# A change to a kernel

A Trainium2 kernel in Tile for eight cores. Each change is traced through the code before it is run; then its result is given, and at the end why.

## The inputs

From the reference program:

~~~python
D_MODEL = 1024
BATCH = 1
SEQ = 512
DEPTH = 1
EPS = 1e-6
SGU_CHUNK = 128
SGU_GROUPS = 8
SGU_WIDTH = D_MODEL
SGU_GROUP_DIM = SGU_WIDTH // SGU_GROUPS
GLA_HEADS = 4
GLA_DK = D_MODEL // 2
GLA_DV = D_MODEL
GLA_HEAD_DK = GLA_DK // GLA_HEADS
GLA_HEAD_DV = GLA_DV // GLA_HEADS
GLA_LOWRANK = 16
GLA_GATE_NORMALIZER = 16.0
GLA_CHUNK = 64
D_FF = -(-(8 * D_MODEL) // (3 * 256)) * 256
IN_SIZES = (SGU_WIDTH, SGU_WIDTH, GLA_DK, GLA_DK, GLA_DV, GLA_DV, GLA_LOWRANK, D_MODEL, D_MODEL)
IN_COLS = 2 * SGU_WIDTH + 2 * GLA_DK + 2 * GLA_DV + GLA_LOWRANK + 2 * D_MODEL
kernel_name = "hybrid_gmlp_gla_gated_merge"
_drawn_inputs = setup_float32
def setup_float32(seed: int = 0) -> dict:
    key = jax.random.key(0)
    ks = jax.random.split(key, 24)
    L = DEPTH
    nrm = jax.random.normal
    def dense(k, fan_in, fan_out):
        return nrm(k, (L, fan_in, fan_out), jnp.float32) * fan_in ** -0.5
    def gain(k, d):
        return 1.0 + 0.05 * nrm(k, (L, d), jnp.float32)
    return {
        "x": nrm(ks[0], (BATCH, SEQ, D_MODEL), jnp.float32),
        "norm1_w": gain(ks[1], D_MODEL),
        "w_in": dense(ks[2], D_MODEL, IN_COLS),
        "b_in": 0.02 * nrm(ks[3], (L, IN_COLS), jnp.float32),
        "sgu_ln_w": gain(ks[4], SGU_WIDTH),
        "sgu_ln_b": 0.02 * nrm(ks[5], (L, SGU_WIDTH), jnp.float32),
        "sgu_w": 0.5 * SGU_CHUNK ** -0.5 * nrm(ks[6], (L, SGU_GROUPS, SGU_CHUNK, SGU_CHUNK), jnp.float32),
        "sgu_b": 1.0 + 0.1 * nrm(ks[7], (L, SGU_GROUPS, SGU_CHUNK), jnp.float32),
        "w_gk2": dense(ks[8], GLA_LOWRANK, GLA_DK),
        "b_gk": 0.1 * nrm(ks[9], (L, GLA_DK), jnp.float32),
        "gla_norm_w": gain(ks[10], GLA_HEAD_DV),
        "w_branch_a": dense(ks[11], SGU_WIDTH, D_MODEL),
        "w_branch_b": dense(ks[12], GLA_DV, D_MODEL),
        "w_out": dense(ks[13], D_MODEL, D_MODEL),
        "norm2_w": gain(ks[14], D_MODEL),
        "w_ffn_gate": dense(ks[15], D_MODEL, D_FF),
        "w_ffn_up": dense(ks[16], D_MODEL, D_FF),
        "w_ffn_down": dense(ks[17], D_FF, D_MODEL),
        "final_norm_w": 1.0 + 0.05 * nrm(ks[18], (D_MODEL,), jnp.float32),
    }
def setup_float32(seed=0):
    import zlib
    import numpy as np
    out = dict(_drawn_inputs(seed))
    spreads = {}
    factors = {'b_in': 3.514,
     'sgu_ln_w': 8.0,
     'sgu_ln_b': 38.011,
     'b_gk': 4.032,
     'gla_norm_w': 3.379,
     'sgu_b': 2.785,
     'norm2_w': 2.834}
    for name, (base, spread) in spreads.items():
        noise = np.random.default_rng([zlib.crc32(name.encode()), seed]).standard_normal(out[name].shape)
        drawn = base * np.exp(spread * noise) if base else spread * noise
        out[name] = __import__('jax').numpy.asarray(drawn.astype(out[name].dtype))
    for name, factor in factors.items():
        out[name] = (out[name] * factor).astype(out[name].dtype)
    return out
def setup_inputs():
    return {k: jnp.asarray(v).astype(jnp.bfloat16) for k, v in setup_float32(0).items()}
~~~

## The kernel

This version passes the check below. Lines that stand in the diff are not repeated here, as marked.

~~~python
import numpy as np
import ml_dtypes
import concourse.bass as bass
from concourse import mybir
BF = mybir.dt.bfloat16
F32 = mybir.dt.float32
U8 = mybir.dt.uint8
AF = mybir.ActivationFunctionType
ALU = mybir.AluOpType
AX = mybir.AxisListType
ALL = ("core_a", "core_b", "hbm")
EPS = 1e-6
U0, V0, Q0, K0, VG0, R0, GL0, GA0, GB0 = 0, 1024, 2048, 2560, 3072, 4096, 5120, 5136, 6160
FJ = ((0, 128), (1, 128), (2, 96))
def input_shard_spec():
    return {
        "sgu_ln_w": (None, ALL),
        "sgu_ln_b": (None, ALL),
        "sgu_w": (None, ALL, None, None),
        "sgu_b": (None, ALL, None),
        "w_gk2": (None, None, ("core_a", "core_b")),
        "b_gk": (None, ("core_a", "core_b")),
        "gla_norm_w": (None, "hbm"),
        "w_branch_a": (None, None, ALL),
        "w_branch_b": (None, None, ALL),
        "w_out": (None, None, ALL),
        "norm2_w": (None, ALL),
        "w_ffn_gate": (None, None, ALL),
        "w_ffn_up": (None, None, ALL),
        "w_ffn_down": (None, None, ALL),
        "final_norm_w": (ALL,),
    }
def _table(nc):
    s = np.arange(128)[:, None]
    t = np.arange(128)[None, :]
    ident = np.eye(128, dtype=np.float32)
    caus = (s <= t).astype(np.float32)
    low = (s <= 63).astype(np.float32)
    cols = np.concatenate([low, np.ones_like(low), 1 - low, np.zeros_like(low)], axis=1)
    bf = np.concatenate([ident, caus, caus - low, cols], axis=1).astype(ml_dtypes.bfloat16)
    raw = np.concatenate([np.ascontiguousarray(bf).view(np.uint8), caus.astype(np.uint8)], axis=1)
    return nc.inline_tensor(np.ascontiguousarray(raw), name="tab"), bf.shape[1]
def kernel(tc, ins, outs):
    nc = tc.nc
    out = outs[0]
    tab_d, nbf = _table(nc)
    x = ins["x"][0]
    w_in = ins["w_in"][0]
    b_in = ins["b_in"]
    pe, act, dve, g, sp = nc.tensor, nc.scalar, nc.vector, nc.gpsimd, nc.sync
    with (
        tc.sbuf_pool(name="sb", bufs=1) as sb,
        tc.psum_pool(name="ps", bufs=8) as pp,
    ):
        def ps(shape=(128, 512), dtype=F32):
            return pp.tile(list(shape), dtype, name="ps")
        def sbt(shape, dtype, name):
            return sb.tile(list(shape), dtype, name=name)
        stat_all = sbt([128, 8, 8], F32, "stat_all")
        ya_all = [sbt([128, 8, 256], BF, f"ya_all{i}") for i in range(2)]
        ssq_all = [sbt([128, 8, 2], F32, f"ssq_all{i}") for i in range(2)]
        yb_all = [sbt([128, 8, 256], BF, f"yb_all{i}") for i in range(2)]
        mg_all = [sbt([128, 8, 256], BF, f"mg_all{i}") for i in range(2)]
# ... lines 64 to 82 stand in the diff
            dve.memset(wz[:], 0.0)
            mhalf = sbt([128, 4], F32, "mhalf")
            dve.memset(mhalf[:], -0.5)
            one1 = sbt([128, 1], F32, "one1")
            dve.memset(one1[:], 1.0)
            x_sb = sbt([128, 4, 1024], BF, "x_sb")
            tab = sbt([128, 2 * nbf + 128], U8, "tab")
            rowA = sbt([8, 128], BF, "rowA")
            wgk2 = sbt([16, 128], BF, "wgk2")
            growr = sbt([1, 128], BF, "growr")
            glrow = sbt([1, 16], BF, "glrow")
# ... lines 94 to 136 stand in the diff
            win(wu[:], own + U0)
            fence(wq[:])
            win(wr[:], own + R0)
            fence(wvg[:])
            win(wga[:], own + GA0)
            fence(wu[:])
            win(wgb[:], own + GB0)
            prev = [wga, wgb]
            def bulk(dst, src, tile):
                fence(prev[0][:] if prev[0] is not wd else prev[0][:96])
                sp.dma_start(dst, src)
                prev.pop(0)
                prev.append(tile)
            xc = sbt([128, 4, 128], BF, "xc")
            wd = sbt([128, 8, 3, 128], BF, "wd")
            wg_ = sbt([128, 8, 352], BF, "wg_")
            wup = sbt([128, 8, 352], BF, "wup")
            wf = sbt([128, 128], BF, "wf")
            bulk(wa[:], ins["w_branch_a"][0].rearrange("(k p) c -> p k c", p=128), wa)
            bulk(wb[:], ins["w_branch_b"][0].rearrange("(k p) c -> p k c", p=128), wb)
            bulk(xc[:], x[:, bass.ds(own, 128)].rearrange("(t p) c -> p t c", p=128), xc)
            bulk(wo[:], ins["w_out"][0].rearrange("(k p) c -> p k c", p=128), wo)
            bulk(wg_[:], ins["w_ffn_gate"][0].rearrange("(k p) c -> p k c", p=128), wg_)
            bulk(wup[:], ins["w_ffn_up"][0].rearrange("(k p) c -> p k c", p=128), wup)
            wdv = ins["w_ffn_down"][0].rearrange("(r f) c -> f r c", r=8)
            for j, m in FJ:
                bulk(wd[:m, :, j, :], wdv[j * 128:j * 128 + m], wd)
            sp.dma_start(wf[:], ins["final_norm_w"].rearrange("(o c) -> o c", o=1).broadcast_to([128, 128]))
            bfv = tab[:, 0:2 * nbf].bitcast(BF)
# ... lines 166 to 172 stand in the diff
            pw1 = ps((128, 8), BF)
            pe.transpose(pw1[:], rowA[:], ident[0:8, 0:8])
            w1 = sbt([128, 8], F32, "w1")
            dve.tensor_copy(w1[:], pw1[:])
            xnT = sbt([128, 8, 512], BF, "xnT")
            ss = sbt([128, 4], F32, "ss")
            ss2 = sbt([128, 4], F32, "ss2")
            rs = sbt([128, 4], F32, "rs")
            junkA = sbt([128, 1024], BF, "junkA")
            junkD = sbt([128, 1024], BF, "junkD")
            def sq(t, eng):
                if eng == "A":
                    act.activation(junkA[:], x_sb[:, t, :], AF.Square, accum_out=ss[:, t:t + 1])
# ... lines 186 to 207 stand in the diff
                pe.matmul(psv[:, 0:128], lhsT=ones[0:1, :], rhs=brow, start=False, stop=extra is None)
                if extra is not None:
                    pe.matmul(psv[:, 128:144], lhsT=ones[0:1, :], rhs=extra, start=False, stop=True)
            def colmaj(pst, w, i, ks=range(8)):
                for k in ks:
                    pe.matmul(pst[:, 0:256], lhsT=w[:, k, :], rhs=xnT[:, k, i * 256:i * 256 + 256], start=(k == 0), stop=(k == 7))
            gl = sbt([128, 4, 16], BF, "gl")
            glT = sbt([16, 4, 128], BF, "glT")
            pv = [None] * 2
            def vtile(t):
                if t % 2 == 0:
# ... lines 219 to 225 stand in the diff
                if t == 0:
                    pgl[0] = ps((16, 4, 128), BF)
                pe.transpose(pgl[0][:, t, :], gl[:, t, :], ident)
                dve.tensor_copy(glT[:, t, :], pgl[0][:, t, :])
            def zt(t):
                if t == 0:
                    pz[0] = ps((128, 4, 128))
                pe.matmul(pz[0][:, t, :], lhsT=glT[:, t, :], rhs=wgk2[:], start=True, stop=False)
                pe.matmul(pz[0][:, t, :], lhsT=ones[0:1, :], rhs=growr[:], start=False, stop=True)
# ... lines 235 to 258 stand in the diff
            zt(2)
            colmaj(pk[0], wkk, 0, range(4, 8))
            zt(3)
            spl = sbt([128, 4, 128], BF, "spl")
            act.activation(spl[:], pz[0][:], AF.Softplus, scale=-1.0)
            pbc = ps((128, 12), BF)
            pe.transpose(pbc[:], rowB[:], ident[0:12, 0:12])
            bco = sbt([128, 12], F32, "bco")
            dve.tensor_copy(bco[:], pbc[:])
            bhalf = sbt([128, 12], F32, "bhalf")
            dve.tensor_scalar(bhalf[:], pbc[:], 0.5, None, ALU.mult)
            nwh = sbt([128, 1], F32, "nwh")
            dve.tensor_scalar(nwh[:], pbc[:, 9:10], 8.0, None, ALU.mult)
            CU, CR, CGA, CGB, CQ, CK, CN2, CLN = 0, 4, 5, 6, 7, 8, 10, 11
            pk[1] = ps((128, 256))
            colmaj(pk[1], wkk, 1)
            kb = sbt([128, 512], BF, "kb")
            qb = sbt([128, 512], BF, "qb")
            for i in range(2):
                dve.tensor_scalar(kb[:, i * 256:i * 256 + 256], pk[i][:], bco[:, CK:CK + 1], None, ALU.add)
            pct = ps((128, 4, 128))
            pcs = ps((128, 4, 4))
            for t in range(4):
                pe.matmul(pct[:, t, :], lhsT=spl[:, t, :], rhs=tri, start=True, stop=True)
                pe.matmul(pcs[:, t, 0:3], lhsT=spl[:, t, :], rhs=cols, start=True, stop=True)
            eb = sbt([128, 512], BF, "eb")
            enb = sbt([128, 512], BF, "enb")
            es = sbt([128, 4, 3], F32, "es")
            pctf = pct[:].rearrange("p t c -> p (t c)")
            H = (slice(0, 256), slice(256, 512))
            act.activation(es[:], pcs[:, :, 0:3], AF.Exp, scale=-1.0 / 16)
            act.activation(enb[:, H[0]], pctf[:, H[0]], AF.Exp, scale=1.0 / 16)
# ... lines 291 to 362 stand in the diff
            S1 = sbt([128, 128], F32, "S1")
# ... lines 364 to 379 stand in the diff
            ssr = [sbt([128, 2], F32, f"ssr{i}") for i in range(2)]
            def omat(i):
                po[i] = ps((128, 256))
                for t2 in range(2):
                    t = 2 * i + t2
                    pe.matmul(po[i][:, t2 * 128:t2 * 128 + 128], lhsT=vg[:, t, :], rhs=sc[:, t, :], start=True, stop=(t == 0))
                    if t:
                        pe.matmul(po[i][:, t2 * 128:t2 * 128 + 128], lhsT=sm[:, t - 1, :], rhs=qdec[:, t * 128:t * 128 + 128], start=False, stop=True)
                act.activation(osq[:, H[i]], po[i][:], AF.Square)
            def ssq(i):
                pss = ps((128, 2))
                for t2 in range(2):
                    pe.matmul(pss[:, t2:t2 + 1], lhsT=osq[:, (2 * i + t2) * 128:(2 * i + t2 + 1) * 128], rhs=ones[:, 0:1], start=True, stop=True)
                dve.tensor_copy(ssr[i][:], pss[:])
                gather(ssq_all[i][:], ssr[i][:])
            thr = sbt([128, 512], BF, "thr")
            rb = sbt([128, 512], BF, "rb")
            sr = sbt([128, 512], BF, "sr")
            def rhalf(i):
# ... lines 399 to 405 stand in the diff
            th = {4: sbt([128, 512], BF, "th4"), 5: sbt([128, 512], BF, "th5")}
            def gate(j, w, i):
                c = CGA if j == 4 else CGB
# ... lines 409 to 415 stand in the diff
            var = sbt([128, 4], F32, "var")
            rv = sbt([128, 4], F32, "rv")
            rv2 = sbt([128, 4], F32, "rv2")
            ln = sbt([128, 4, 128], BF, "ln")
            dve.tensor_reduce(smm[:], stat_all[:].rearrange("p r s -> p s r"), AX.X, ALU.add)
            dve.tensor_scalar(mu[:], smm[:], 1.0 / 1024, None, ALU.mult)
            dve.tensor_tensor(m2[:], mu[:, 0:4], mu[:, 0:4], ALU.mult)
            dve.tensor_tensor(var[:], mu[:, 4:8], m2[:], ALU.subtract)
# ... lines 424 to 512 stand in the diff
            rh = [sbt([128, 256], F32, f"rh{i}") for i in range(2)]
            def hrstd_a(i):
# ... lines 515 to 522 stand in the diff
                    dve.tensor_scalar(dgn[:], ident, hrs[:, t2:t2 + 1], 32.0, ALU.mult, ALU.mult)
                    dgs.append(dgn)
                return dgs
            def hrstd_b(i, dgs):
                prh = ps((128, 256))
                for t2 in range(2):
                    pe.matmul(prh[:, t2 * 128:(t2 + 1) * 128], lhsT=ones[:], rhs=dgs[t2][:], start=True, stop=True)
                dve.tensor_copy(rh[i][:], prh[:])
            def ffn_mm(i, j, m, w):
                p = ps((128, 256))
# ... lines 533 to 538 stand in the diff
                sg_ = sbt([128, 256], BF, f"sg{i}{j}")
                act.activation(sg_[:m], gs[:m], AF.Silu)
                us = sbt([128, 256], BF, f"us{i}{j}")
# ... lines 542 to 592 stand in the diff
                if t:
                    final(t - 1)
            final(3)
~~~

## The check

Each version is built for the chip and then run in the instruction-level simulator with its race detector on. The run must end, and the outputs must be finite and agree with the reference within bounds. A version can fail by a data race, a semaphore race, a deadlock, NaN or inf, wrong values, a read of memory that it has not written, or a refusal by the build. The simulator fills memory that was never written with NaN and refuses most reads of bytes that still belong to an earlier tile. Tile gives a tile its slot at its first write; tiles of one tag take their slots in the order in which the code first writes them, while other ready work may be reordered; a deadlock over slots is found when the kernel is built.

## Change 1, to the kernel above

~~~diff
--- before.py
+++ after.py
@@ -64,19 +64,24 @@
         h_all = [sbt([128, 8, 256], BF, f"h_all{i}") for i in range(2)]
         hs_all = [sbt([128, 8, 2], F32, f"hs_all{i}") for i in range(2)]
         act_all = [[sbt([m, 8, 256], BF, f"act_all{i}{j}") for j, m in FJ] for i in range(2)]
-        fin_all = [sbt([128, 8, 65], F32, f"fin_all{t}") for t in range(4)]
+        fin_all = [sbt([128, 8, 66], F32, f"fin_all{t}") for t in range(4)]
         shared = [stat_all, *ya_all, *ssq_all, *yb_all, *mg_all, *h_all, *hs_all, *act_all[0], *act_all[1], *fin_all]
-        NS = len(shared)
+        NS = 25
         with (
             tc.collective(replica_groups=[list(range(8))], shared_outs=[a[:] for a in shared], sems=NS) as cc,
             tc.manual_schedule(),
         ):
             nsem = [0]
+            def send(dst, src, sem=None):
+                if sem is None:
+                    sem = cc.sems[nsem[0]]
+                    nsem[0] += 1
+                return sem, cc.remote_dma_broadcast_einops(dst, src, remote_sem=sem, repeat="R p f -> S p R f")
             def gather(dst, src):
-                sem = cc.sems[nsem[0]]
-                nsem[0] += 1
-                inc = cc.remote_dma_broadcast_einops(dst, src, remote_sem=sem, repeat="R p f -> S p R f")
+                sem, inc = send(dst, src)
                 cc.wait_inc(sem, inc, acquire=[dst])
+            def powneg(dst, src, add, n):
+                g.scalar_tensor_tensor(dst, src, add, mhalf[:, 0:n], ALU.add, ALU.pow)
             ones = sbt([128, 128], BF, "ones")
             dve.memset(ones[:], 1.0)
             wz = sbt([128, 512], BF, "wz")
@@ -94,43 +99,41 @@
             wsg = sbt([128, 128], BF, "wsg")
             bsg = sbt([1, 128], BF, "bsg")
             lnbr = sbt([1, 128], BF, "lnbr")
+            wv = sbt([128, 8, 144], BF, "wv")
+            wkk, wq, wvg, wu, wr, wga, wgb, wa, wb, wo = (
+                sbt([128, 8, 128], BF, n) for n in ("wkk", "wq", "wvg", "wu", "wr", "wga", "wgb", "wa", "wb", "wo"))
             sp.dma_start(x_sb[:, 0, :], x[0:128, :])
             act.dma_start(tab[:], tab_d[:, :])
-            act.dma_start(x_sb[:, 1, :], x[128:256, :])
+            sp.dma_start(x_sb[:, 1, :], x[128:256, :])
             act.dma_start(rowA[:], ins["norm1_w"][0].rearrange("(k p) -> k p", p=128))
-            sp.dma_start(x_sb[:, 2, :], x[256:384, :])
+            act.dma_start(x_sb[:, 2, :], x[256:384, :])
+            sp.dma_start(wv[:, :, 128:144], w_in[:, GL0:GL0 + 16].rearrange("(k p) c -> p k c", p=128))
+            act.dma_start(x_sb[:, 3, :], x[384:512, :])
             pid = sp.partition_id()
             pidg = g.partition_id()
             pidv = dve.partition_id()
             own = pid * 128
             owng = pidg * 128
-            def wload(name, off, n=128):
-                w = sbt([128, 8, n], BF, name)
-                return w
-            wv = sbt([128, 8, 144], BF, "wv")
-            wkk, wq, wvg, wu, wr, wga, wgb, wa, wb, wo = (
-                sbt([128, 8, 128], BF, n) for n in ("wkk", "wq", "wvg", "wu", "wr", "wga", "wgb", "wa", "wb", "wo"))
             def win(dst, off, n=128):
                 sp.dma_start(dst, w_in[:, bass.ds(off, n)].rearrange("(k p) c -> p k c", p=128))
             win(wv[:, :, 0:128], own + V0)
-            sp.dma_start(wv[:, :, 128:144], w_in[:, GL0:GL0 + 16].rearrange("(k p) c -> p k c", p=128))
-            act.dma_start(x_sb[:, 3, :], x[384:512, :])
-            for d, s_ in ((wgk2, ins["w_gk2"][0]), (growr, ins["b_gk"][:, :]), (glrow, b_in[:, GL0:GL0 + 16]),
-                          (wsg, ins["sgu_w"][0, 0]), (bsg, ins["sgu_b"][0]), (lnbr, ins["sgu_ln_b"][:, :])):
-                act.dma_start(d[:], s_)
+            sp.dma_start(wgk2[:], ins["w_gk2"][0])
+            sp.dma_start(growr[:], ins["b_gk"][:, :])
             rowsv = sbt([1, 4, 128], BF, "rowsv")
             g.dma_start(rowsv[:], b_in[:, 0:4096].rearrange("o (j c) -> o j c", c=1024)[:, :, bass.ds(owng, 128)])
+            g.dma_start(glrow[:], b_in[:, GL0:GL0 + 16])
             rowB = sbt([12, 128], BF, "rowB")
-            g.dma_start(rowB[0:5, :], b_in[0, 0:5120].rearrange("(j c) -> j c", c=1024)[:, bass.ds(owng, 128)])
-            g.dma_start(rowB[5:7, :], b_in[0, 5136:7184].rearrange("(j c) -> j c", c=1024)[:, bass.ds(owng, 128)])
             g.dma_start(rowB[7:9, :], b_in[0, 2048:3072].rearrange("(j c) -> j c", c=512)[:, bass.ds((pidg // 2) * 128, 128)])
-            g.dma_start(rowB[9:10, :], ins["gla_norm_w"][:, :])
-            g.dma_start(rowB[10:11, :], ins["norm2_w"][:, :])
-            g.dma_start(rowB[11:12, :], ins["sgu_ln_w"][:, :])
+            def rowb_rest():
+                g.dma_start(rowB[0:5, :], b_in[0, 0:5120].rearrange("(j c) -> j c", c=1024)[:, bass.ds(owng, 128)])
+                g.dma_start(rowB[5:7, :], b_in[0, 5136:7184].rearrange("(j c) -> j c", c=1024)[:, bass.ds(owng, 128)])
             def fence(ap):
                 sp.keepalive_nop([sp.lower_ap(ap)])
             win(wkk[:], (pid // 2) * 128 + K0)
             win(wq[:], (pid // 2) * 128 + Q0)
+            for d, s_ in ((rowB[9:10, :], ins["gla_norm_w"][:, :]), (rowB[10:11, :], ins["norm2_w"][:, :]), (rowB[11:12, :], ins["sgu_ln_w"][:, :]),
+                          (wsg[:], ins["sgu_w"][0, 0]), (bsg[:], ins["sgu_b"][0]), (lnbr[:], ins["sgu_ln_b"][:, :])):
+                sp.dma_start(d, s_)
             fence(wv[:])
             win(wvg[:], own + VG0)
             fence(wkk[:])
@@ -166,7 +169,7 @@
             ident, caus, tri, cols = bfv[:, 0:128], bfv[:, 128:256], bfv[:, 256:384], bfv[:, 384:387]
             mask = tab[:, 2 * nbf:2 * nbf + 128]
             warm = ps()
-            for _ in range(8):
+            for _ in range(10):
                 pe.matmul(warm[:], lhsT=wz[:, 0:128], rhs=wz[:], start=True, stop=True)
             dsp = sbt([128, 1], F32, "dsp")
             act.activation(dsp[:], one1[:], AF.Softplus)
@@ -186,22 +189,25 @@
                 else:
                     dve.scalar_tensor_tensor(junkD[:], x_sb[:, t, :], 1.0, x_sb[:, t, :], ALU.mult, ALU.mult, accum_out=ss[:, t:t + 1])
             def rstd(t):
-                g.tensor_scalar(ss2[:, t:t + 1], ss[:, t:t + 1], 1024 * EPS, None, ALU.add)
-                g.tensor_tensor(rs[:, t:t + 1], ss2[:, t:t + 1], mhalf[:, 0:1], ALU.pow)
-            def tpose(t):
+                powneg(rs[:, t:t + 1], ss[:, t:t + 1], 1024 * EPS, 1)
+            def diag(t):
                 dg = sbt([128, 128], BF, f"dg{t}")
                 dve.tensor_scalar(dg[:], ident, rs[:, t:t + 1], 32.0, ALU.mult, ALU.mult)
+                return dg
+            def tmm(t, dg, hh):
+                pt = ps((128, 4, 128))
+                for k4 in range(4):
+                    k = hh * 4 + k4
+                    pe.matmul(pt[:, k4, :], lhsT=x_sb[:, t, k * 128:(k + 1) * 128], rhs=dg[:], start=True, stop=True)
+                return pt
+            def tev(t, pt, hh, eng):
                 sl = slice(t * 128, t * 128 + 128)
-                for hh in range(2):
-                    pt = ps((128, 4, 128))
+                if eng == "D":
+                    dve.tensor_tensor(xnT[:, 4 * hh:4 * hh + 4, sl], pt[:], w1[:, 4 * hh:4 * hh + 4].unsqueeze(2).broadcast_to([128, 4, 128]), ALU.mult)
+                else:
                     for k4 in range(4):
-                        k = hh * 4 + k4
-                        pe.matmul(pt[:, k4, :], lhsT=x_sb[:, t, k * 128:(k + 1) * 128], rhs=dg[:], start=True, stop=True)
-                    if hh == 0:
-                        dve.tensor_tensor(xnT[:, 0:4, sl], pt[:], w1[:, 0:4].unsqueeze(2).broadcast_to([128, 4, 128]), ALU.mult)
-                    else:
-                        for k4 in range(4):
-                            act.activation(xnT[:, 4 + k4, sl], pt[:, k4, :], AF.Copy, scale=w1[:, 4 + k4:5 + k4])
+                        k = 4 * hh + k4
+                        act.activation(xnT[:, k, sl], pt[:, k4, :], AF.Copy, scale=w1[:, k:k + 1])
             def tokmaj(psv, t, w, n, brow, extra=None):
                 for k in range(8):
                     pe.matmul(psv, lhsT=xnT[:, k, t * 128:(t + 1) * 128], rhs=w[:, k, :n], start=(k == 0), stop=False)
@@ -219,7 +225,8 @@
                     pv[t // 2] = ps((128, 2, 144))
                 p = pv[t // 2]
                 tokmaj(p[:, t % 2, :], t, wv, 144, rowsv[:, 1, :], glrow[:])
-                dve.tensor_copy(gl[:, t, :], p[:, t % 2, 128:144])
+            def vget(t):
+                dve.tensor_copy(gl[:, t, :], pv[t // 2][:, t % 2, 128:144])
             pgl = [None]
             pz = [None]
             def glt(t):
@@ -235,24 +242,41 @@
             sq(0, "A")
             rstd(0)
             sq(1, "D")
+            rowb_rest()
             rstd(1)
-            tpose(0)
+            d0 = diag(0)
+            p0 = [tmm(0, d0, 0), tmm(0, d0, 1)]
+            tev(0, p0[0], 0, "D")
             sq(2, "A")
             rstd(2)
-            tpose(1)
-            sq(3, "D")
+            d1 = diag(1)
+            tev(0, p0[1], 1, "D")
+            p1 = [tmm(1, d1, 0), tmm(1, d1, 1)]
+            sq(3, "A")
             rstd(3)
+            tev(1, p1[0], 0, "A")
+            d2 = diag(2)
+            tev(1, p1[1], 1, "D")
             vtile(0)
-            tpose(2)
+            p2 = [tmm(2, d2, 0), tmm(2, d2, 1)]
+            d3 = diag(3)
+            tev(2, p2[0], 0, "D")
+            tev(2, p2[1], 1, "A")
             vtile(1)
+            p3 = [tmm(3, d3, 0), tmm(3, d3, 1)]
+            tev(3, p3[0], 0, "D")
+            tev(3, p3[1], 1, "D")
+            vget(0)
             glt(0)
-            tpose(3)
             vtile(2)
+            vget(1)
             glt(1)
             zt(0)
             vtile(3)
+            vget(2)
             glt(2)
             zt(1)
+            vget(3)
             pk = [ps((128, 256)), None]
             colmaj(pk[0], wkk, 0, range(0, 4))
             glt(3)
@@ -291,72 +315,48 @@
             act.activation(eb[:, H[0]], pctf[:, H[0]], AF.Exp, scale=-1.0 / 16)
             act.activation(enb[:, H[1]], pctf[:, H[1]], AF.Exp, scale=1.0 / 16)
             act.activation(eb[:, H[1]], pctf[:, H[1]], AF.Exp, scale=-1.0 / 16)
-            pwt = ps((128, 128), BF)
-            pe.transpose(pwt[:], wsg[:], ident)
-            wT = sbt([128, 128], BF, "wT")
-            dve.tensor_tensor(wT[:], pwt[:], caus, ALU.mult)
-            pq = [ps((128, 256)), ps((128, 256))]
-            colmaj(pq[0], wq, 0)
-            dve.tensor_scalar(qb[:, H[0]], pq[0][:], bco[:, CQ:CQ + 1], None, ALU.add)
-            prow = ps((1, 128))
-            pe.matmul(prow[:], lhsT=ones[:, 0:1], rhs=wT[:], start=True, stop=True)
-            rsw = sbt([1, 128], BF, "rsw")
-            dve.tensor_copy(rsw[:], prow[:])
-            colmaj(pq[1], wq, 1)
-            dve.tensor_scalar(qb[:, H[1]], pq[1][:], bco[:, CQ:CQ + 1], None, ALU.add)
-            pbt = ps((128, 128))
-            pe.matmul(pbt[:], lhsT=lnbr[:], rhs=rsw[:], start=True, stop=False)
-            pe.matmul(pbt[:], lhsT=ones[0:1, :], rhs=bsg[:], start=False, stop=True)
-            btile = sbt([128, 128], F32, "btile")
-            dve.tensor_copy(btile[:], pbt[:])
             kdec = sbt([128, 512], BF, "kdec")
             qdec = sbt([128, 512], BF, "qdec")
             sc = sbt([128, 4, 128], BF, "sc")
             g.memset(sc[:], 0.0)
-            for i in range(2):
-                dve.tensor_tensor(kdec[:, H[i]], kb[:, H[i]], enb[:, H[i]], ALU.mult)
-                dve.tensor_tensor(qdec[:, H[i]], qb[:, H[i]], eb[:, H[i]], ALU.mult)
             gv = sbt([128, 4, 128], BF, "gv")
             st = sbt([128, 2, 4], F32, "st")
             jv = sbt([128, 128], BF, "jv")
-            for t in range(4):
-                act.activation(gv[:, t, :], pv[t // 2][:, t % 2, 0:128], AF.Gelu_apprx_tanh, accum_out=st[:, 0, t:t + 1])
-                dve.scalar_tensor_tensor(jv[:], gv[:, t, :], 1.0, gv[:, t, :], ALU.mult, ALU.mult, accum_out=st[:, 1, t:t + 1])
-            gather(stat_all[:], st[:].rearrange("p a b -> p (a b)"))
             vg = sbt([128, 4, 128], BF, "vg")
             keT = sbt([128, 3, 128], BF, "keT")
+            def qhalf(i):
+                pq = ps((128, 256))
+                colmaj(pq, wq, i)
+                dve.tensor_scalar(qb[:, H[i]], pq[:], bco[:, CQ:CQ + 1], None, ALU.add)
+            def decay(i):
+                dve.tensor_tensor(kdec[:, H[i]], kb[:, H[i]], enb[:, H[i]], ALU.mult)
+                dve.tensor_tensor(qdec[:, H[i]], qb[:, H[i]], eb[:, H[i]], ALU.mult)
+            def gelv(t):
+                act.activation(gv[:, t, :], pv[t // 2][:, t % 2, 0:128], AF.Gelu_apprx_tanh, accum_out=st[:, 0, t:t + 1])
+            def gsq(t):
+                act.activation(jv[:], gv[:, t, :], AF.Square, accum_out=st[:, 1, t:t + 1])
             pke = [None]
-            def vgh(i):
+            def vgmm(i):
                 pvg = ps((128, 2, 128))
                 for t2 in range(2):
                     tokmaj(pvg[:, t2, :], 2 * i + t2, wvg, 128, rowsv[:, 3, :])
+                return pvg
+            def vgev(i, pvg):
                 act.activation(vg[:, 2 * i:2 * i + 2, :], pvg[:], AF.Copy)
-            def scores(i):
+            def scmm(i):
                 psc = ps((128, 2, 128))
                 for t2 in range(2):
                     sl = slice((2 * i + t2) * 128, (2 * i + t2) * 128 + 128)
                     pe.matmul(psc[:, t2, :], lhsT=kdec[:, sl], rhs=qdec[:, sl], start=True, stop=True)
+                return psc
+            def scev(i, psc):
                 dve.copy_predicated(sc[:, 2 * i:2 * i + 2, :], mask.unsqueeze(1).broadcast_to([128, 2, 128]), psc[:])
             def ketr(t):
-                if t == 0:
-                    pke[0] = ps((128, 3, 128), BF)
                 pe.transpose(pke[0][:, t, :], kdec[:, t * 128:(t + 1) * 128], ident)
-            vgh(0)
-            scores(0)
-            ketr(0)
-            ketr(1)
-            dve.tensor_copy(keT[:, 0:2, :], pke[0][:, 0:2, :])
-            vgh(1)
-            scores(1)
-            ketr(2)
-            dve.tensor_copy(keT[:, 2, :], pke[0][:, 2, :])
-            pu = [ps((128, 256)), ps((128, 256))]
-            gu = sbt([128, 512], BF, "gu")
-            colmaj(pu[0], wu, 0)
-            act.activation(gu[:, H[0]], pu[0][:], AF.Gelu_apprx_tanh, bias=bco[:, CU:CU + 1])
-            pU = ps((128, 3, 128))
-            for n in range(3):
-                pe.matmul(pU[:, n, :], lhsT=keT[:, n, :], rhs=vg[:, n, :], start=True, stop=True)
+            pU = [None] * 3
+            def umm(n):
+                pU[n] = ps((128, 128))
+                pe.matmul(pU[n][:], lhsT=keT[:, n, :], rhs=vg[:, n, :], start=True, stop=True)
             E = lambda n, c: es[:, n, c:c + 1]
             sm = sbt([128, 3, 128], BF, "sm")
             S0 = sbt([128, 128], F32, "S0")
@@ -364,16 +364,48 @@
             S2 = sbt([128, 128], F32, "S2")
             T1 = sbt([128, 128], F32, "T1")
             T2 = sbt([128, 128], F32, "T2")
-            dve.tensor_scalar(sm[:, 0, :], pU[:, 0, :], E(0, 2), E(1, 0), ALU.mult, ALU.mult)
-            dve.tensor_scalar(S0[:], pU[:, 0, :], E(0, 2), None, ALU.mult)
-            dve.tensor_scalar(T1[:], pU[:, 1, :], E(1, 2), None, ALU.mult)
-            dve.tensor_scalar(T2[:], pU[:, 2, :], E(2, 2), None, ALU.mult)
+            gu = sbt([128, 512], BF, "gu")
+            def uhalf(i):
+                pu = ps((128, 256))
+                colmaj(pu, wu, i)
+                act.activation(gu[:, H[i]], pu[:], AF.Gelu_apprx_tanh, bias=bco[:, CU:CU + 1])
+            qhalf(0)
+            decay(0)
+            qhalf(1)
+            decay(1)
+            for t in range(2):
+                gelv(t)
+            v0 = vgmm(0)
+            vgev(0, v0)
+            sc0 = scmm(0)
+            pke[0] = ps((128, 3, 128), BF)
+            ketr(0)
+            ketr(1)
+            dve.tensor_copy(keT[:, 0:2, :], pke[0][:, 0:2, :])
+            scev(0, sc0)
+            for t in range(2, 4):
+                gelv(t)
+            for t in range(4):
+                gsq(t)
+            gather(stat_all[:], st[:].rearrange("p a b -> p (a b)"))
+            v1 = vgmm(1)
+            vgev(1, v1)
+            umm(0)
+            dve.tensor_scalar(sm[:, 0, :], pU[0][:], E(0, 2), E(1, 0), ALU.mult, ALU.mult)
+            sc1 = scmm(1)
+            ketr(2)
+            dve.tensor_copy(keT[:, 2, :], pke[0][:, 2, :])
+            scev(1, sc1)
+            umm(1)
+            umm(2)
+            dve.tensor_scalar(S0[:], pU[0][:], E(0, 2), None, ALU.mult)
+            act.activation(T1[:], pU[1][:], AF.Copy, scale=E(1, 2))
+            act.activation(T2[:], pU[2][:], AF.Copy, scale=E(2, 2))
+            uhalf(0)
             dve.scalar_tensor_tensor(S1[:], S0[:], E(1, 1), T1[:], ALU.mult, ALU.add)
             dve.tensor_scalar(sm[:, 1, :], S1[:], E(2, 0), None, ALU.mult)
             dve.scalar_tensor_tensor(S2[:], S1[:], E(2, 1), T2[:], ALU.mult, ALU.add)
             dve.tensor_scalar(sm[:, 2, :], S2[:], E(3, 0), None, ALU.mult)
-            colmaj(pu[1], wu, 1)
-            act.activation(gu[:, H[1]], pu[1][:], AF.Gelu_apprx_tanh, bias=bco[:, CU:CU + 1])
             po = [None] * 2
             osq = sbt([128, 512], BF, "osq")
             og = [sbt([128, 256], BF, f"og{i}") for i in range(2)]
@@ -399,7 +431,7 @@
                 pr = ps((128, 256))
                 colmaj(pr, wr, i)
                 act.activation(thr[:, H[i]], pr[:], AF.Tanh, bias=bhalf[:, CR:CR + 1], scale=0.5)
-                dve.tensor_scalar(rb[:, H[i]], pr[:], bco[:, CR:CR + 1], None, ALU.add)
+                act.activation(rb[:, H[i]], pr[:], AF.Identity, bias=bco[:, CR:CR + 1])
                 dve.scalar_tensor_tensor(sr[:, H[i]], thr[:, H[i]], 1.0, rb[:, H[i]], ALU.add, ALU.mult)
             def ogate(i):
                 dve.scalar_tensor_tensor(og[i][:], po[i][:], nwh[:], sr[:, H[i]], ALU.mult, ALU.mult)
@@ -409,7 +441,37 @@
                 pg = ps((128, 256))
                 colmaj(pg, w, i)
                 act.activation(th[j][:, H[i]], pg[:], AF.Tanh, bias=bhalf[:, c:c + 1], scale=0.5)
+            wT = sbt([128, 128], BF, "wT")
+            rsw = sbt([1, 128], BF, "rsw")
+            btile = sbt([128, 128], F32, "btile")
+            id2 = sbt([128, 128], BF, "id2")
+            g.tensor_scalar(id2[:], ident, 2.0, None, ALU.mult)
+            hp = (pidv // 2) * 2
+            yb = [sbt([128, 128], BF, f"yb{t}") for t in range(4)]
+            def ybhalf_a(i):
+                s1 = sbt([128, 2], F32, f"sp{i}")
+                rp = sbt([128, 2], F32, f"rp{i}")
+                one = lambda o: ssq_all[i][:, bass.ds(o, 1), :].rearrange("p o f -> p (o f)")
+                dve.tensor_tensor(s1[:], one(hp), one(hp + 1), ALU.add)
+                powneg(rp[:], s1[:], 256 * 128 * EPS, 2)
+                return rp
+            def ybhalf_b(i, rp):
+                prs = ps((128, 256))
+                for t2 in range(2):
+                    dgn = sbt([128, 128], BF, f"dgp{i}{t2}")
+                    dve.tensor_scalar(dgn[:], ident, rp[:, t2:t2 + 1], None, ALU.mult)
+                    pe.matmul(prs[:, t2 * 128:(t2 + 1) * 128], lhsT=ones[:], rhs=dgn[:], start=True, stop=True)
+                for t2 in range(2):
+                    sl = slice(t2 * 128, t2 * 128 + 128)
+                    dve.tensor_tensor(yb[2 * i + t2][:], prs[:, sl], og[i][:, sl], ALU.mult)
+                    gather(yb_all[i][:, :, sl], yb[2 * i + t2][:])
             omat(0)
+            uhalf(1)
+            ssq(0)
+            omat(1)
+            pwt = ps((128, 128), BF)
+            pe.transpose(pwt[:], wsg[:], ident)
+            dve.tensor_tensor(wT[:], pwt[:], caus, ALU.mult)
             smm = sbt([128, 8], F32, "smm")
             mu = sbt([128, 8], F32, "mu")
             m2 = sbt([128, 4], F32, "m2")
@@ -424,89 +486,74 @@
             dve.tensor_scalar(rv[:], var[:], 0.0, EPS, ALU.max, ALU.add)
             g.tensor_tensor(rv2[:], rv[:], mhalf[:], ALU.pow)
             rhalf(0)
-            ssq(0)
+            r0 = ybhalf_a(0)
             ogate(0)
-            for t in range(4):
+            ssq(1)
+            ybhalf_b(0, r0)
+            for t in range(2):
                 dve.tensor_scalar(ln[:, t, :], gv[:, t, :], mu[:, t:t + 1], rv2[:, t:t + 1], ALU.subtract, ALU.mult)
-            omat(1)
+            prow = ps((1, 128))
+            pe.matmul(prow[:], lhsT=ones[:, 0:1], rhs=wT[:], start=True, stop=True)
+            dve.tensor_copy(rsw[:], prow[:])
             rhalf(1)
-            ssq(1)
+            pbt = ps((128, 128))
+            pe.matmul(pbt[:], lhsT=lnbr[:], rhs=rsw[:], start=True, stop=False)
+            pe.matmul(pbt[:], lhsT=ones[0:1, :], rhs=bsg[:], start=False, stop=True)
+            dve.tensor_copy(btile[:], pbt[:])
+            r1 = ybhalf_a(1)
+            ogate(1)
             ya = [sbt([128, 256], BF, f"ya{i}") for i in range(2)]
             yt = [sbt([128, 2, 128], BF, f"yt{i}") for i in range(2)]
-            for i in range(2):
+            def mix(i):
                 pm = ps((128, 2, 128))
                 for t2 in range(2):
                     pe.matmul(pm[:, t2, :], lhsT=ln[:, 2 * i + t2, :], rhs=wT[:], start=True, stop=True)
                 dve.scalar_tensor_tensor(yt[i][:], pm[:], bco[:, CLN:CLN + 1], btile[:].unsqueeze(1).broadcast_to([128, 2, 128]), ALU.mult, ALU.add)
                 dve.tensor_tensor(ya[i][:], yt[i][:].rearrange("p a b -> p (a b)"), gu[:, H[i]], ALU.mult)
                 gather(ya_all[i][:], ya[i][:])
-            ogate(1)
-            id2 = sbt([128, 128], BF, "id2")
-            g.tensor_scalar(id2[:], ident, 2.0, None, ALU.mult)
-            hp = (pidv // 2) * 2
-            yb = [sbt([128, 256], BF, f"yb{i}") for i in range(2)]
-            def ybhalf_a(i):
-                s1 = sbt([128, 2], F32, f"sp{i}")
-                rp = sbt([128, 2], F32, f"rp{i}")
-                one = lambda o: ssq_all[i][:, bass.ds(o, 1), :].rearrange("p o f -> p (o f)")
-                dve.tensor_tensor(s1[:], one(hp), one(hp + 1), ALU.add)
-                dve.tensor_scalar(s1[:], s1[:], 256 * 128 * EPS, None, ALU.add)
-                g.tensor_tensor(rp[:], s1[:], mhalf[:, 0:2], ALU.pow)
-                dgs = []
-                for t2 in range(2):
-                    dgn = sbt([128, 128], BF, f"dgp{i}{t2}")
-                    dve.tensor_scalar(dgn[:], ident, rp[:, t2:t2 + 1], None, ALU.mult)
-                    dgs.append(dgn)
-                return dgs
-            def ybhalf_b(i, dgs):
-                prs = ps((128, 256))
-                for t2 in range(2):
-                    pe.matmul(prs[:, t2 * 128:(t2 + 1) * 128], lhsT=ones[:], rhs=dgs[t2][:], start=True, stop=True)
-                dve.tensor_tensor(yb[i][:], prs[:], og[i][:], ALU.mult)
-                gather(yb_all[i][:], yb[i][:])
+            mix(0)
             gate(4, wga, 0)
-            d0 = ybhalf_a(0)
+            ybhalf_b(1, r1)
+            for t in range(2, 4):
+                dve.tensor_scalar(ln[:, t, :], gv[:, t, :], mu[:, t:t + 1], rv2[:, t:t + 1], ALU.subtract, ALU.mult)
+            mix(1)
             gate(5, wgb, 0)
-            ybhalf_b(0, d0)
-            d1 = ybhalf_a(1)
             gate(4, wga, 1)
-            ybhalf_b(1, d1)
-            gate(5, wgb, 1)
-            mm = {}
-            def branch(key, w, src, i):
+            ma = [None, None]
+            def abranch(i):
                 p = ps((128, 256))
                 for k in range(8):
-                    pe.matmul(p[:], lhsT=w[:, k, :], rhs=src[i][:, k, :], start=(k == 0), stop=(k == 7))
-                m = sbt([128, 256], BF, f"m{key}{i}")
-                dve.scalar_tensor_tensor(m[:], th[key][:, H[i]], 1.0, p[:], ALU.add, ALU.mult)
-                mm[key, i] = m
-            def merge(i):
-                mg = sbt([128, 256], BF, f"mg{i}")
-                dve.tensor_tensor(mg[:], mm[4, i][:], mm[5, i][:], ALU.add)
-                gather(mg_all[i][:], mg[:])
-            w2h = sbt([128, 1], F32, "w2h")
-            dve.tensor_copy(w2h[:], bhalf[:, CN2:CN2 + 1])
+                    pe.matmul(p[:], lhsT=wa[:, k, :], rhs=ya_all[i][:, k, :], start=(k == 0), stop=(k == 7))
+                ma[i] = sbt([128, 256], BF, f"ma{i}")
+                dve.scalar_tensor_tensor(ma[i][:], th[4][:, H[i]], 1.0, p[:], ALU.add, ALU.mult)
+            def bquart(t):
+                i, sl = t // 2, slice((t % 2) * 128, (t % 2) * 128 + 128)
+                p = ps((128, 128))
+                for k in range(8):
+                    pe.matmul(p[:], lhsT=wb[:, k, :], rhs=yb_all[i][:, k, sl], start=(k == 0), stop=(k == 7))
+                m = sbt([128, 128], BF, f"mb{t}")
+                dve.scalar_tensor_tensor(m[:], th[5][:, t * 128:t * 128 + 128], 1.0, p[:], ALU.add, ALU.mult)
+                mg = sbt([128, 128], BF, f"mg{t}")
+                dve.tensor_tensor(mg[:], m[:], ma[i][:, sl], ALU.add)
+                gather(mg_all[i][:, :, sl], mg[:])
             wf32 = sbt([128, 128], BF, "wf32")
-            hT = [None, None]
-            def wout(i):
-                phh = ps((128, 256))
-                for t2 in range(2):
-                    pe.matmul(phh[:, t2 * 128:(t2 + 1) * 128], lhsT=xc[:, 2 * i + t2, :], rhs=id2[:], start=(t2 == 0), stop=False, skip_group_check=True)
+            hT = [sbt([128, 256], BF, f"hT{i}") for i in range(2)]
+            hsq = [sbt([128, 256], BF, f"hsq{i}") for i in range(2)]
+            def wout(t):
+                i, sl = t // 2, slice((t % 2) * 128, (t % 2) * 128 + 128)
+                phh = ps((128, 128))
+                pe.matmul(phh[:], lhsT=xc[:, t, :], rhs=id2[:], start=True, stop=False)
                 for k in range(8):
-                    pe.matmul(phh[:], lhsT=wo[:, k, :], rhs=mg_all[i][:, k, :], start=False, stop=(k == 7), skip_group_check=True)
-                hw = sbt([128, 256], BF, f"hw{i}")
-                dve.tensor_scalar(hw[:], phh[:], w2h[:], None, ALU.mult)
-                gather(h_all[i][:], hw[:])
-                hsq = sbt([128, 256], BF, f"hsq{i}")
-                act.activation(hsq[:], phh[:], AF.Square, scale=0.5)
-                h = sbt([128, 256], BF, f"hT{i}")
-                act.activation(h[:], phh[:], AF.Copy, scale=0.5)
-                hT[i] = h
-                return hsq
-            def hsum(i, hsq):
+                    pe.matmul(phh[:], lhsT=wo[:, k, :], rhs=mg_all[i][:, k, sl], start=False, stop=(k == 7))
+                hw = sbt([128, 128], BF, f"hw{t}")
+                dve.tensor_scalar(hw[:], phh[:], bhalf[:, CN2:CN2 + 1], None, ALU.mult)
+                gather(h_all[i][:, :, sl], hw[:])
+                act.activation(hsq[i][:, sl], phh[:], AF.Square, scale=0.5)
+                act.activation(hT[i][:, sl], phh[:], AF.Copy, scale=0.5)
+            def hsum(i):
                 pst = ps((128, 2))
                 for t2 in range(2):
-                    pe.matmul(pst[:, t2:t2 + 1], lhsT=hsq[:, t2 * 128:(t2 + 1) * 128], rhs=ones[:, 0:1], start=True, stop=True)
+                    pe.matmul(pst[:, t2:t2 + 1], lhsT=hsq[i][:, t2 * 128:(t2 + 1) * 128], rhs=ones[:, 0:1], start=True, stop=True)
                 hsr = sbt([128, 2], F32, f"hsr{i}")
                 dve.tensor_copy(hsr[:], pst[:])
                 gather(hs_all[i][:], hsr[:])
@@ -515,8 +562,7 @@
                 hsm = sbt([128, 2], F32, f"hsm{i}")
                 hrs = sbt([128, 2], F32, f"hrs{i}")
                 dve.tensor_reduce(hsm[:], hs_all[i][:].rearrange("p r s -> p s r"), AX.X, ALU.add)
-                dve.tensor_scalar(hsm[:], hsm[:], 1024 * EPS, None, ALU.add)
-                g.tensor_tensor(hrs[:], hsm[:], mhalf[:, 0:2], ALU.pow)
+                powneg(hrs[:], hsm[:], 1024 * EPS, 2)
                 dgs = []
                 for t2 in range(2):
                     dgn = sbt([128, 128], BF, f"dgh{i}{t2}")
@@ -533,6 +579,7 @@
                 for k in range(8):
                     pe.matmul(p[:m, :], lhsT=w[:, k, j * 128:j * 128 + m], rhs=h_all[i][:, k, :], start=(k == 0), stop=(k == 7))
                 return p
+            asem, ainc = [None, None], [0, 0]
             def ffn_evac(i, j, m, pgt, put):
                 gs = sbt([128, 256], BF, f"gs{i}{j}")
                 dve.tensor_tensor(gs[:m], pgt[:m, :], rh[i][:m], ALU.mult)
@@ -542,51 +589,62 @@
                 dve.tensor_tensor(us[:m], put[:m, :], rh[i][:m], ALU.mult)
                 ac = sbt([128, 256], BF, f"ac{i}{j}")
                 dve.tensor_tensor(ac[:m], us[:m], sg_[:m], ALU.mult)
-                gather(act_all[i][j][:], ac[:m])
-            branch(4, wa, ya_all, 0)
-            branch(5, wb, yb_all, 0)
-            merge(0)
-            branch(4, wa, ya_all, 1)
-            branch(5, wb, yb_all, 1)
-            merge(1)
-            q0 = wout(0)
-            hsum(0, q0)
-            q1 = wout(1)
-            hsum(1, q1)
+                asem[i], inc = send(act_all[i][j][:], ac[:m], asem[i])
+                ainc[i] += inc
+                if j == 2:
+                    cc.wait_inc(asem[i], ainc[i], acquire=[a[:] for a in act_all[i]])
+            abranch(0)
+            bquart(0)
+            bquart(1)
+            abranch(1)
+            gate(5, wgb, 1)
+            wout(0)
+            wout(1)
+            bquart(2)
+            hsum(0)
+            bquart(3)
             dve.tensor_scalar(wf32[:], wf[:], 32.0, None, ALU.mult)
-            for i in range(2):
+            def ffn(i, between=None):
                 a0 = ffn_mm(i, 0, 128, wg_)
                 dg_ = hrstd_a(i)
                 b0 = ffn_mm(i, 0, 128, wup)
                 hrstd_b(i, dg_)
                 ffn_evac(i, 0, 128, a0, b0)
+                if between:
+                    between()
                 for j, m in FJ[1:]:
                     a_ = ffn_mm(i, j, m, wg_)
                     b_ = ffn_mm(i, j, m, wup)
                     ffn_evac(i, j, m, a_, b_)
+                    if j == 1 and between:
+                        hsum(1)
+            def second():
+                wout(2)
+                wout(3)
+            ffn(0, second)
+            ffn(1)
             def down(t):
                 i, t2 = t // 2, t % 2
-                fn = sbt([128, 65], F32, f"fn{t}")
+                fn = sbt([128, 66], F32, f"fn{t}")
                 pd = ps((128, 128))
                 pe.matmul(pd[:], lhsT=hT[i][:, t2 * 128:(t2 + 1) * 128], rhs=ident, start=True, stop=False)
                 for j, m in FJ:
                     for r in range(8):
                         pe.matmul(pd[:], lhsT=act_all[i][j][:, r, t2 * 128:(t2 + 1) * 128], rhs=wd[:m, r, j, :], start=False, stop=(j == 2 and r == 7))
+                g.memset(fn[:, 65:66], 0.0)
                 fj = sbt([128, 128], BF, f"fj{t}")
                 dve.tensor_tensor(fn[:, 0:64].bitcast(BF), pd[:], wf32[:], ALU.mult)
                 act.activation(fj[:], pd[:], AF.Square, accum_out=fn[:, 64:65])
                 gather(fin_all[t][:], fn[:])
             def final(t):
                 s1 = sbt([128, 1], F32, f"fs1{t}")
-                s2 = sbt([128, 1], F32, f"fs2{t}")
                 s3 = sbt([128, 1], F32, f"fs3{t}")
                 dve.tensor_reduce(s1[:], fin_all[t][:, :, 64], AX.X, ALU.add)
-                dve.tensor_scalar(s2[:], s1[:], 1024 * EPS, None, ALU.add)
-                g.tensor_tensor(s3[:], s2[:], mhalf[:, 0:1], ALU.pow)
+                powneg(s3[:], s1[:], 1024 * EPS, 1)
                 o = sbt([128, 8, 128], BF, f"o{t}")
                 src = fin_all[t][:, :, 0:64].bitcast(BF)
-                dve.tensor_scalar(o[:, 0:5, :], src[:, 0:5, :], s3[:], None, ALU.mult)
-                act.activation(o[:, 5:8, :], src[:, 5:8, :], AF.Copy, scale=s3[:])
+                dve.tensor_scalar(o[:, 0:6, :], src[:, 0:6, :], s3[:], None, ALU.mult)
+                act.activation(o[:, 6:8, :], src[:, 6:8, :], AF.Copy, scale=s3[:])
                 sp.dma_start(out[0, t * 128:(t + 1) * 128, :], o[:].rearrange("p r c -> p (r c)"))
             for t in range(4):
                 down(t)
~~~

### Trace

1. Hunks in order.
   - Head: `fin_all` goes from 65 to 66 columns, `NS` becomes the literal 25, `gather` splits into `send` plus wait, and `powneg` is new on `g`.
   - Loads: `x_sb`, `wv`, `wgk2`, `growr`, `glrow`, `rowB`, `wsg`, `bsg` and `lnbr` move between queues; `rowb_rest` is deferred.
   - Warm-up goes from 8 to 10 matmuls.
   - Transpose stage: `tpose` splits into `diag`, `tmm`, `tev`; `vget` splits from `vtile`; the prologue is reordered.
   - Middle: q, scores, U and gelu are reordered; `pU` becomes three tiles; some work moves to `act`.
   - Late part: `yb`, `mg`, `hw` go by quarter into slices of `yb_all`, `mg_all`, `h_all`.
   - FFN and tail: each half's three activation sends share one semaphore; `wout(2)`, `wout(3)`, `hsum(1)` move inside `ffn(0)`; `fn` gets a memset column.

2. Semaphore count. Is 25 enough for `cc.sems[nsem[0]]`? The old list has 1+2+2+2+2+2+2+6+4 = 23 tiles. New fresh semaphores: stat 1, ssq 2, ya 2, yb 4, mg 4, h 4, hs 2, act 2 (one per half), fin 4, which sums to 25. The last index is 24, so it fits exactly.

3. Can the shared activation semaphore be met by the wrong increments? `asem[i], inc = send(act_all[i][j][:], ac[:m], asem[i])` allocates at j=0 and reuses at j=1 and 2, while `ainc[i] += inc` totals three sends. The only wait is at `j == 2`, for the total, with `acquire` over all three tiles. The Trainium skill's DMA page warns that two DMAs in flight on one semaphore can satisfy a partial count. No partial count is waited for here, and the total needs every increment of all three. `act_all` is read only in `down`, after `ffn(1)`. Closed.

4. `powneg`: `g.scalar_tensor_tensor(dst, src, add, mhalf[:, 0:n], ALU.add, ALU.pow)` gives (src + add)^-0.5. For n=1 the shapes are [128,1]; for n=2, [128,2]. Sources `ss`, `s1`, `hsm` and `mhalf` are SBUF fp32, so the Pool's lack of PSUM access does not matter. The additive constants match the removed pairs. The Trainium skill does not say that this form is refused on the Pool, nor that it is accepted; this stays a small build risk. `ss2` stays declared with no access printed.

5. Loads. `rowB` is transposed whole, `rowB[:]` with 12 rows. Writers: 7:9 on `g`, then 9, 10 and 11 on `sp`, and 0:5 and 5:7 in `rowb_rest()`, called after `sq(1, "D")` and before `pbc`. All twelve rows are written before the read in code order. `wv[:, :, 128:144]`, `glrow`, `wgk2`, `growr`, `wsg`, `bsg`, `lnbr` and all four `x_sb` slices each still have one writer. `wv` is now created before its first DMA. The removed `wload` has no printed caller.

6. Prologue by hand. `diag(0)` follows `rstd(0)`. `p0` writes two full banks (4×128 fp32 = 2 KiB each), read by `tev(0,...)` on DVE. For t=1, half 0 goes to `act` with `k = 4 * hh + k4` = 0..3 and half 1 to DVE with `w1[:, 4:8]`. For t=3 both go to DVE. `vtile(0)` comes after both `tev(0)`, `vtile(1)` after both `tev(1)`, `vtile(2)` and `vtile(3)` after the last `tev`. `vget(t)` precedes `glt(t)` for t = 0, 1, 2 and 3; `vget(3)` stands before `glt(3)`. No read runs ahead of its writer.

7. Does `vget` meet a PE write in the same bank? `vget(0)` reads `pv[0]` after `vtile(1)` finished in code; `vget(2)` of `pv[1]` follows `vtile(3)`. The dependency tracking covers engines sharing a tile. In `tokmaj` the second group's start clears bits over the bank, but the PSUM page of the Trainium skill says data is kept, and the first group has already ended.

8. Could eight PSUM slots deadlock? Live tiles in code order: `pv[0]` plus two of `p2` make 3; then `pv[0]`, `pgl`, `pv[1]`, `pz`, `pk[0]` make 5. At `pct`, `pcs` there are `pv` twice plus two, 4. At `pke` there are `pv[1]`, `sc0`, `pke`, 3. At `umm(2)` there are three `pU`. Around `omat(1)`, `po[0]` and `po[1]` stand with one or two short tiles. In `ffn`, `a0`, `b0`, `prh` make 3, and `second()` runs after their evacuation. The maximum is 5, so no first write needs a slot freed only by later code.

9. Middle order. `umm(0)` and `umm(1)` use `keT[:, 0:2, :]` and `vg[:, 0:2, :]` from `vgev(0)`; `umm(2)` follows `vgev(1)` and `ketr(2)`'s copy. `sm[:, 0]`, `S0`, `S1`, `S2` are formed before `omat(0)` and `omat(1)`, with the old formulas. `T1` and `T2` on `act` use a per-partition scale `E(1, 2)`, `E(2, 2)`, a form ACTIVATE has. `gsq` computes the square with an fp32 `accum_out` into `st[:, 1, t]`; all eight columns of `st` are written before the stat gather. `rb` through `AF.Identity` with bias is pr + b, the same value.

10. Late order. `ssq(0)` precedes `ybhalf_a(0)` and `ogate(0)` precedes `ybhalf_b(0)`; likewise `ssq(1)`, `ybhalf_a(1)`, `ogate(1)`, `ybhalf_b(1)`. `wT`, `rsw` and `btile` are made before `mix(0)`; `ln` 0,1 before `mix(0)` and 2,3 before `mix(1)`. `gu` has both halves from `uhalf`. Tags `yb0..3`, `mb0..3`, `ma0..1`, `mg0..3`, `hw0..3` do not collide in the printed lines.

11. Quarters. For t=2, `bquart` has i=1, columns 0:128, `th[5]` columns 256:384; `gate(5, wgb, 1)` and `abranch(1)` stand before it. Does `wout(t)` read an unfilled slice? `wout(0)` and `wout(1)` follow `bquart(0)`, `bquart(1)`; `wout(2)` and `wout(3)` run in `second()`, after `bquart(3)`. Each gather writes and acquires its own disjoint slice, so a remote write to columns 128:256 cannot touch what a reader of 0:128 uses.

12. FFN. `ffn(0)` reads all of `h_all[0]`, filled by `wout(0)`, `wout(1)`; `hrstd_a(0)` reads `hs_all[0]` after `hsum(0)`. `hsum(1)` runs at j=1 after `second()` filled both halves of `hsq[1]`, before `ffn(1)`. Cross-core waits depend only on sends earlier in the common code, so no cycle forms. `bhalf[:, CN2:CN2 + 1]` replaces its own copy `w2h`.

13. Tail. `fn` columns 0:64, 64:65 and 65:66 are all written before the 66-column send, the last by `g.memset`, so no NaN travels. `final` reads column 64 and 0:64; the output split 0:6 and 6:8 covers eight blocks. Space grows by 4 × 32 bytes in `fin_all`, which is small.

14. Weighing. No fault was found. The riskiest new access is the read of `act_all` under one semaphore, closed by the wait `cc.wait_inc(asem[i], ainc[i], acquire=...)` on the full total. What remains is legality of the Pool's fused op and of sliced remote destinations. The forecast is a pass.

Verdict before the run: it passes the check (chance of passing: 82 in 100).

### Result

The version was refused by the build.

~~~text
ValueError: I-245: Engine Pool is invalid for TensorScalarPtr instruction. Must be DVE. A scalar_tensor_tensor runs only on the Vector engine (DVE), and the compiler refuses the program. Use nc.vector.scalar_tensor_tensor
~~~

## Trying a fix

The message names Engine Pool and a scalar_tensor_tensor, which runs only on DVE. The added helper `powneg` issues exactly that: `g.scalar_tensor_tensor(dst, src, add, mhalf[:, 0:n], ALU.add, ALU.pow)`, with `g` bound to `nc.gpsimd`. `rstd`, `ybhalf_a`, `hrstd_a` and `final` all call it, 4 + 2 + 2 + 4 = 12 times. The other printed `scalar_tensor_tensor` calls are on `dve`. Step 4 left this form open as a build risk. The repair can supply (src + add)^-0.5 from instructions that the Pool accepts. The passing kernel's `rstd` used `g.tensor_scalar` with `ALU.add`, then `g.tensor_tensor` with `ALU.pow`. Putting that pair in the helper mends every caller and keeps both operations on the Pool. Moving the fused form to `dve` would rest on a DVE power that no printed line shows.

~~~diff
--- before.py
+++ after.py
@@ -81,6 +81,8 @@
                 sem, inc = send(dst, src)
                 cc.wait_inc(sem, inc, acquire=[dst])
+            pnsum = sbt([128, 2], F32, "pnsum")
             def powneg(dst, src, add, n):
-                g.scalar_tensor_tensor(dst, src, add, mhalf[:, 0:n], ALU.add, ALU.pow)
+                g.tensor_scalar(pnsum[:, 0:n], src, add, None, ALU.add)
+                g.tensor_tensor(dst, pnsum[:, 0:n], mhalf[:, 0:n], ALU.pow)
             ones = sbt([128, 128], BF, "ones")
             dve.memset(ones[:], 1.0)
~~~

Both instructions have the forms that the earlier `rstd` built with. `pnsum` is written and read only by the Pool, on the same partitions, and Tile tracks its reuse across the 12 calls, so no wait cycle arises. It holds at most n = 2 columns and costs 8 bytes per partition before padding. The main remaining risk is a fault that the refusal hid: the sliced remote destinations, the shared activation semaphore or the reordered work. That risk is moderate. Chance of passing: 80 in 100.

The patched version passed the check.

The run confirms that the Pool accepts the separate sum and power from all 12 calls, and that no further fault shows in the check; the patched version was not run on a chip. The patch cures the fault. It gives up only the fusion inside `powneg`, and its calls share one scratch tile, `pnsum`. For `ybhalf_a`, `hrstd_a` and `final`, the sum could instead return to `dve`, as before the change.

## Why change 1 failed

The deciding rule comes from the build's message: a `scalar_tensor_tensor` has a legal form on the Vector engine only. Shapes, dtypes, memory and values play no part. Before the change nothing of that kind was issued on `g` in the printed lines. `rstd` made the sum with a Pool `tensor_scalar`, `ybhalf_a`, `hrstd_a` and `final` made it with a `dve.tensor_scalar`, and all four left the power to `g.tensor_tensor`.

On a chip. The build refuses this version, so no program exists and nothing reaches a chip.

The trace in hindsight. Step 4 reached the fatal line and let it go. It checked shapes, dtypes, memory and constants, and then called the form "a small build risk". A legality question was left open on an instruction issued from four functions, yet step 14 wrote "No fault was found", named the `act_all` read as the riskiest access, and listed legality only as a remainder while forecasting a pass.

The printed code gave a signal: every `scalar_tensor_tensor` printed before the change is on `dve`, while the old `rstd` spent two `g` instructions on this very sum and power. That does not prove the refusal, but it makes the new engine the leading suspect.

Step 1 has a small slip that does not bear on the refusal: it lists `wv` among the loads that move between queues, but the load of `wv[:, :, 128:144]` stays on `sp` and only stands earlier.

The 25 semaphores of step 2 recount correctly. The other risk that step 14 kept, the sliced remote destinations, stayed in the patched version, which passed.

To carry over. When a change issues a `scalar_tensor_tensor` on the Pool, check the engine before the operands: the build accepts that instruction on the Vector engine only, even though the separate `tensor_scalar` and `tensor_tensor` pass on the Pool.
